# A change to a kernel

A Trainium2 kernel in raw Bass. Each change is traced through the code before it is run; then its result is given, and at the end why.

## The inputs

From the reference program:

~~~python
D_MODEL = 1024
BATCH = 1
SEQ = 512
DEPTH = 2
CHUNK = 64
N_MIXERS = 2
N_A_LAYERS = (DEPTH + 1) // 2
N_B_LAYERS = DEPTH // 2
SGU_CHUNK = 2 * CHUNK
SGU_HALF = D_MODEL
SGU_GROUPS = 16
SGU_GROUP_DIM = SGU_HALF // SGU_GROUPS
RWKV_HEAD_DIM = 64
RWKV_HEADS = D_MODEL // RWKV_HEAD_DIM
DECAY_LORA = 64
AAA_LORA = 64
GATE_LORA = 160
GN_EPS = 64e-5
N_SHIFT_MIX = 6
FFN_DIM = 2816
CONV_WIDTH = 3
RMS_EPS = 1e-6
GRID_W = 64
NORM_EPS = 1e-6
NA_HEADS = 8
NA_HEAD_DIM = 64
NA_WIDTH = NA_HEADS * NA_HEAD_DIM
NA_KH_MAX = 8
NA_KW = 16
SSD_D_INNER = D_MODEL
SSD_HEAD_DIM = 64
SSD_HEADS = SSD_D_INNER // SSD_HEAD_DIM
SSD_GROUPS = 4
SSD_STATE = 128
SSD_CONV = 4
SSD_CHUNK = 128
SSD_CONV_DIM = SSD_D_INNER + 2 * SSD_GROUPS * SSD_STATE
DT_MIN = 0.001
DT_MAX = 0.1
EVEN_SPLITS = [NA_WIDTH, 2 * NA_WIDTH, 3 * NA_WIDTH,
               3 * NA_WIDTH + SSD_D_INNER,
               3 * NA_WIDTH + SSD_D_INNER + SSD_CONV_DIM]
EVEN_MIX_WIDTH = NA_WIDTH + SSD_D_INNER
def setup_inputs(seed=0):
    out = dict(first_inputs(seed))
    for name, value in second_inputs(seed + 1).items():
        if name != "x":
            out[name + "_2"] = value
    return out
def setup_inputs(seed=0):
    import zlib
    import numpy as np
    out = dict(_drawn_inputs(seed))
    spreads = {}
    factors = {'sgu_g_v': 3.076,
     'rwkv_w1': 8.0,
     'rwkv_w2': 8.0,
     'rwkv_a1': 8.0,
     'rwkv_a2': 8.0,
     'rwkv_ln_b': 4.823,
     'na_q_norm_2': 8.0,
     'na_k_norm_2': 8.0,
     'na_rel_bias_2': 8.0,
     'ssd_conv_b_2': 5.096,
     'ssd_D_2': 7.26,
     'ssd_out_norm_2': 3.558,
     'odd_mix_norm_2': 8.0,
     'gqa_q_norm_2': 8.0,
     'gqa_k_norm_2': 8.0,
     'ffn_norm_2': 3.324}
    for name, (base, spread) in spreads.items():
        noise = np.random.default_rng([zlib.crc32(name.encode()), seed]).standard_normal(out[name].shape)
        drawn = base * np.exp(spread * noise) if base else spread * noise
        out[name] = __import__('jax').numpy.asarray(drawn.astype(out[name].dtype))
    for name, factor in factors.items():
        out[name] = (out[name] * factor).astype(out[name].dtype)
    return out
~~~

## The kernel

This version passes the check below. Parts that the changes do not touch are left out, as marked.

~~~python
from contextlib import ExitStack, contextmanager
import numpy as np
import concourse.bass as bass
from concourse import mybir
F32 = mybir.dt.float32
F32R = mybir.dt.float32r
ACT = mybir.ActivationFunctionType
ALU = mybir.AluOpType
AX = mybir.AxisListType.X
P = 128
T = 512
D = 1024
KD = D // P
CH = 128
NCH = T // CH
FFN = 2816
KF = FFN // P
HD = 64
NH = 16
R = 4
# ... lines 21 to 31 left out
def places(parts):
    at, out = 0, {}
# ... lines 34 to 39 left out
def build(nc, dram, out):
    with ExitStack() as whole:
# ... lines 42 to 46 left out
        arena = sbuf("arena", [P, 64, T])
# ... lines 48 to 53 left out
        spare = nc.alloc_sbuf_tensor_at("spare", [P, 4, T], F32, offset=high_at)
# ... lines 55 to 60 left out
        psum = whole.enter_context(nc.psum_tensor("psum", [P, 8, T], F32))
# ... lines 62 to 68 left out
        def phase(*names):
            sems = [nc.alloc_semaphore(f"{n}_{phases[0]}") for n in names]
            phases[0] += 1
            with nc.Block() as block:
                yield block, *sems
            for s in sems:
                nc.gpsimd.sem_clear(s)
                nc.release_semaphore(s)
# ... lines 77 to 95 left out
        def flat(x):
            return x.rearrange("p a t -> p (a t)")
        def span(i, n):
            return flat(arena[:, i:i + n, :])
        ORDER = ["sgu_in", "sgu_out", "up0", "down0", "rwkv_r", "rwkv_k", "rwkv_v", "rwkv_o", "up1", "down1",
# ... lines 101 to 106 left out
        class Stream:
# ... lines 108 to 115 left out
            def place(self, r):
                m, part = divmod(r, len(self.parts))
                k0, nk = self.parts[part]
                return m, k0, nk, part == len(self.parts) - 1
# ... lines 120 to 136 left out
        def load_stream(sp, name):
# ... lines 138 to 145 left out
            at = ORDER.index(name) + 1
# ... lines 147 to 150 left out
        class Inputs:
# ... lines 152 to 159 left out
            def high(self, act):
                for i in range(self.n):
                    if self.gain:
                        act.wait_ge(input_scaled, self.scaled_before + i + 1)
                    nc.scalar.activation(self.parts(i)[0], self.whole_tile(i), ACT.Copy).then_inc(input_high, 1)
# ... lines 165 to 181 left out
        def products(pe, name, rhs, taken, inputs=None):
            st = Stream(name)
            def body(g):
                for r in range(st.body):
# ... lines 186 to 189 left out
                    for k in range(nk):
# ... lines 191 to 199 left out
                        mm = nc.tensor.matmul(psum[:, m, :], ring_low[:, r % R, blk], x_high,
                                              start=False, stop=end)
                    mm.then_inc(unit_done, 1)
            loop(pe, st.groups, body)
        def split_high(act, st, g, r):
# ... lines 205 to 209 left out
            nc.scalar.activation(high_r[:, r % HIGHS, 0:nk * P], ring[:, r % R, 0:nk * P], ACT.Copy).then_inc(unit_high, 1)
# ... lines 211 to 278 left out
        def split_tiles(n, src, parts):
            with phase("high_done", "low_done") as (block, high_done, low_done):
                @block.scalar
                def _(act):
                    for i in range(n):
                        nc.scalar.activation(parts(i)[0], src(i), ACT.Copy).then_inc(high_done, 1)
# ... lines 285 to 290 left out
        def norm(src, dst, n, gather, spread, gain, scale, guard, guard_op, parts=None, squares_ready=False):
            with phase("squared", "summed", "guarded", "rooted", "inverted", "spread_done", "scaled", "high_done",
# ... lines 293 to 298 left out
                def _(act):
# ... lines 300 to 305 left out
                    for i in range(n if parts and not leave else 0):
                        act.wait_ge(scaled, i + 1)
                        nc.scalar.activation(parts(i)[0], rows[:, 2 + i % 2, :], ACT.Copy).then_inc(high_done, 1)
# ... lines 309 to 378 left out
        def copy_on(eng, dst, src):
            if eng == "vector":
                return nc.vector.tensor_copy(dst, src)
            return nc.scalar.activation(dst, src, ACT.Copy)
# ... lines 383 to 400 left out
        def conv_ffn(layer):
# ... lines 402 to 406 left out
            with phase("biased", "conv_mid", "conv_done", "gated", "multiplied", "hidden_high", "hidden_low") as \
# ... lines 408 to 449 left out
        def swiglu(layer):
            inputs = ffn_input(lambda i: col("ffn2_g", layer * KD + i))
            name = f"up{layer + 2}"
            with phase("gated", "multiplied", "taken", "hidden_high", "hidden_low") as \
# ... lines 454 to 465 left out
                def _(act):
                    def read(g, r, done):
# ... lines 468 to 471 left out
                        else:
                            nc.scalar.activation(work[:, r // 2, :], psum[:, r, :], ACT.Copy).then_inc(taken, 2)
# ... lines 474 to 486 left out
        with phase("loaded") as (block, loaded):
# ... lines 488 to 497 left out
        def sgu():
# ... lines 499 to 502 left out
            with phase("taken", "ws_loaded", "masked") as (block, taken, ws_loaded, masked):
# ... lines 504 to 511 left out
                def _(dve):
                    split_and_read(dve, "sgu_in", split_low, inputs=inputs)
                    dve.wait_ge(ws_loaded, 16)
                    nc.vector.tensor_tensor(wcv, wcv, con("le").unsqueeze(1).to_broadcast([P, NH, P]),
                                            ALU.mult).then_inc(masked, 1)
# ... lines 517 to 527 left out
            with phase("mixed", "read") as (block, mixed, read):
# ... lines 529 to 547 left out
        def rwkv():
            XN, XX, MX, RR, KK, VV, WW, AA = (8 * i for i in range(8))
# ... lines 550 to 553 left out
            lw1 = span(RR, 5)[:, 0:8 * 288].rearrange("p (k n) -> p k n", k=KD)
            w2 = span(XN, 2)
            a2 = span(XN + 2, 2)
            with phase("loaded", "shifted") as (block, loaded, shifted):
                @block.sync
                def _(sp):
                    sp.dma_start(span(RR, 5)[:, 0:8 * 288], dram["lora1"]).then_inc(loaded, 16)
# ... lines 561 to 567 left out
            def mix(which, i, to):
                return nc.vector.scalar_tensor_tensor(out=tile_of(arena, i + to), in0=tile_of(arena, i + XX),
# ... lines 570 to 579 left out
            LOW_RANK = ((1, [(0, 64, 0, ACT.Tanh)]), (4, [(64, 64, 1, ACT.Copy)]),
                        (5, [(128, 128, 2, ACT.Sigmoid), (256, 32, 3, ACT.Sigmoid)]))
            with phase("mixed", "mix_used", "kept", "cleared", "first_mixed", "mixed_high", "mixed_low") as \
                    (block, mixed, mix_used, kept, cleared, first_mixed, mixed_high, mixed_low):
                @block.vector
                def _(dve):
                    for n, (which, _) in enumerate(LOW_RANK):
                        for i in range(KD):
# ... lines 588 to 590 left out
                            if n == 0:
                                mix(0, i, AA).then_inc(first_mixed, 1)
                @block.tensor
                def _(pe):
                    for n, (which, parts) in enumerate(LOW_RANK):
                        for k in range(KD):
                            pe.wait_ge(mixed, n * KD + k + 1)
                            for at, m, row, _ in parts:
                                mm = nc.tensor.matmul(psum[0:m, row, :], lw1[:, k, at:at + m], arena[:, MX + k, :],
                                                      start=(k == 0), stop=(k == KD - 1))
                            mm.then_inc(mix_used, 1)
                @block.scalar
                def _(act):
                    for n, (which, parts) in enumerate(LOW_RANK):
                        act.wait_ge(mix_used, (n + 1) * KD)
                        for at, m, row, func in parts:
                            nc.scalar.activation(rows[0:m, row, :], psum[0:m, row, :], func).then_inc(kept, 1)
                @block.gpsimd
                def _(pool):
                    nc.gpsimd.memset(rows[HD:P, 0:2, :], 0.0).then_inc(cleared, 1)
                    pool.wait_ge(cleared, 1)
                    part(pool, VV, AA, first_mixed, mixed_high, mixed_low)
            for name, dst, high, low, ahead in (("rwkv_r", RR, VV, AA, (2, WW, MX)), ("rwkv_k", KK, WW, MX, (3, XN, AA)),
                                                ("rwkv_v", VV, XN, AA, None)):
                with phase("mixed", "mixed_high", "mixed_low", "taken") as (block, mixed, mixed_high, mixed_low, taken):
# ... lines 616 to 619 left out
                    def _(dve):
                        def mix_ahead(g, m, done):
                            which, _, to = ahead
                            mix(which, g * R + m, to).then_inc(mixed, 1)
# ... lines 624 to 628 left out
                    def _(act):
                        def read(g, m, done):
                            done()
                            nc.scalar.activation(tile_of(arena, g * R + (m + dst)), psum[:, m, :], ACT.Copy).then_inc(taken, 1)
# ... lines 633 to 638 left out
            with phase("loaded_w", "loaded_a", "cleared", "summed", "kept") as (block, loaded_w, loaded_a, cleared, summed, kept):
                @block.vector
                def _(dve):
                    for w in (w2, a2):
                        nc.vector.memset(w[HD:P, :], 0.0).then_inc(cleared, 1)
# ... lines 644 to 647 left out
                jobs = [(w2, 0, WW, "w0", m) for m in range(KD)] + [(a2, 1, AA, "a0", m) for m in range(KD)]
                @block.tensor
                def _(pe):
                    for n, (w, row, dst, bias, m) in enumerate(jobs):
                        if m == 0:
                            pe.wait_ge(loaded_a if n else loaded_w, 16)
                            pe.wait_ge(cleared, 2 if n else 1)
# ... lines 655 to 659 left out
                def _(act):
                    for n, (w, row, dst, bias, m) in enumerate(jobs):
# ... lines 662 to 664 left out
            with phase("scaled") as (block, scaled):
                @block.vector
                def _(dve):
                    for i in range(KD):
                        nc.vector.tensor_scalar(arena[:, XN + i, :], arena[:, KK + i, :], col("k_k", i), None,
# ... lines 670 to 677 left out
            with phase("tmp_done", "k_done", "rk_done", "bonus_scaled", "summed", "scanned", "mid_done", "centred", "less") as \
                    (block, tmp_done, k_done, rk_done, bonus_scaled, summed, scanned, mid_done, centred, less):
                @block.vector
                def _(dve):
                    for i in range(KD):
                        if i >= 4:
                            dve.wait_ge(k_done, i - 3)
                        nc.vector.tensor_scalar(work[:, i % 4, :], arena[:, AA + i, :], -1.0, col("k_a", i),
                                                ALU.add, ALU.mult).then_inc(tmp_done, 1)
                        for c in range(NCH):
                            s = slice(c * CH, (c + 1) * CH)
                            nc.vector.tensor_tensor_scan(arena[:, XX + i, s], con("ones"), arena[:, WW + i, s], 0.0,
                                                         ALU.mult, ALU.add).then_inc(scanned, 1)
                        dve.wait_ge(tmp_done, i + 1)
                        nc.vector.scalar_tensor_tensor(out=arena[:, KK + i, :], in0=work[:, i % 4, :], scalar=1.0,
                                                       in1=arena[:, KK + i, :], op0=ALU.add, op1=ALU.mult).then_inc(k_done, 1)
# ... lines 694 to 697 left out
                    nc.vector.tensor_tensor(sums, sums, small[:, 0:32].unsqueeze(2).to_broadcast([P, 32, CH]),
                                            ALU.subtract).then_inc(centred, 1)
                    dve.wait_ge(centred, 1)
                    nc.vector.tensor_tensor(whole_of(WW), whole_of(XX), whole_of(WW), ALU.subtract).then_inc(less, 1)
# ... lines 702 to 704 left out
                def _(pool):
                    for i in range(KD):
                        m = arena[:, MX + i, :]
                        pool.wait_ge(k_done, i + 1)
                        nc.gpsimd.tensor_tensor(m, arena[:, RR + i, :], arena[:, KK + i, :], ALU.mult).then_inc(rk_done, 1)
                @block.scalar
                def _(act):
                    for i in range(KD):
                        act.wait_ge(rk_done, i + 1)
                        nc.scalar.activation(arena[:, MX + i, :], arena[:, MX + i, :], ACT.Copy, scale=col("r_k", i)).then_inc(bonus_scaled, 1)
                @block.tensor
                def _(pe):
                    pe.wait_ge(bonus_scaled, KD)
                    for c in range(NCH):
                        for i in range(KD):
                            mm = nc.tensor.matmul(psum[:, 0, c * NH + 2 * i:c * NH + 2 * i + 2],
                                                  arena[:, MX + i, c * CH:(c + 1) * CH], con("halves", 2),
                                                  start=True, stop=True)
                    mm.then_inc(summed, 1)
            with phase("b_done", "e1", "e2", "e3", "mids", "hats", "ends", "bonus_kept") as \
                    (block, b_done, e1, e2, e3, mids, hats, ends, bonus_kept):
                @block.scalar
                def _(act):
# ... lines 728 to 730 left out
                    nc.scalar.activation(whole_of(WW), whole_of(WW), ACT.Exp, scale=-EXP_HALF).then_inc(e3, 1)
                    nc.scalar.activation(small[:, 96:128], small[:, 0:32], ACT.Exp, scale=-EXP_HALF).then_inc(mids, 1)
                @block.gpsimd
                def _(pool):
                    nc.gpsimd.tensor_tensor(whole_of(AA), whole_of(XN), whole_of(AA), ALU.mult).then_inc(b_done, 1)
                @block.vector
                def _(dve):
                    dve.wait_ge(e1, 1)
                    nc.vector.tensor_tensor(whole_of(RR), whole_of(RR), whole_of(MX), ALU.mult).then_inc(hats, 1)
# ... lines 740 to 742 left out
                    nc.vector.tensor_tensor(whole_of(KK), whole_of(KK), whole_of(XX), ALU.mult).then_inc(hats, 1)
                    dve.wait_ge(e3, 1)
                    nc.vector.scalar_tensor_tensor(out=whole_of(WW), in0=whole_of(WW), scalar=-1.0, in1=whole_of(XN),
                                                   op0=ALU.mult, op1=ALU.mult).then_inc(hats, 1)
                    dve.wait_ge(b_done, 1)
                    nc.vector.tensor_tensor(whole_of(AA), whole_of(AA), whole_of(XX), ALU.mult).then_inc(hats, 1)
                    dve.wait_ge(mids, 1)
                    dve.wait_ge(ends, 1)
                    nc.vector.tensor_tensor(scl[:, :, 0:3], end[:, :, 0:3],
                                            small[:, 96:128].rearrange("p (i c) -> p i c", c=NCH)[:, :, 1:4],
                                            ALU.mult).then_inc(ends, 1)
            vt = whole_of(MX).rearrange("p (c f) -> p c f", c=NCH)
            to_tokens(lambda j: arena[:, VV + j, :], KD, vt)
            yt = whole_of(VV).rearrange("p (c f) -> p c f", c=NCH)
            bufs = []
            for s in (XN, XX):
                w = whole_of(s)
                bufs.append(dict(
                    m=w[:, 0:2048].rearrange("p (k h t) -> p k h t", k=4, h=4),
                    x=w[:, 2048:3072].rearrange("p (k h t) -> p k h t", k=2, h=4),
                    xf=w[:, 2048:3072], lb=w[:, 3072:3584].rearrange("p (h t) -> p h t", h=4),
# ... lines 764 to 770 stand in the diff
            LEVELS, UNITS, LAST = 6, 4 * NCH, 4 * (NCH - 1)
            def per_head(ap):
# ... lines 773 to 798 stand in the diff
                        if 0 < u <= LAST:
                            pe.wait_ge(s_kept, 2 * u)
                        if c < NCH - 1:
                            for w, slot in enumerate((AA, KK)):
                                for i in range(2):
                                    tr = nc.tensor.transpose(psum[:, 5, (2 * w + i) * P:(2 * w + i + 1) * P],
                                                             arena[:, slot + i0 + i, cs], con("ident"))
                            tr.then_inc(bk_turned, 1)
                        pe.wait_ge(masked, 5 * u + 5)
                        if c:
                            pe.wait_ge(s_kept, 2 * (u - 3))
                        for j in range(4):
                            if c and j % 2 == 0:
                                nc.tensor.matmul(psum[:, 6, j * HD:(j + 2) * HD], arena[:, WW + i0 + j // 2, cs],
                                                 state[:, i0 + j // 2, :], start=True, stop=False)
                            mm = nc.tensor.matmul(psum[:, 6, j * HD:(j + 1) * HD], bufs[u % 2]["m"][:, AK, j, :],
                                                  values(u, j), start=(c == 0), stop=(c == 0 or j % 2 == 1))
                        mm.then_inc(z_done, 1)
# ... lines 817 to 819 left out
                    def corrections(u):
                        pe.wait_ge(z_kept, u + 1)
                        pe.wait_ge(xt_added, LEVELS * (u + 1))
                        for j in range(4):
                            mm = nc.tensor.matmul(psum[:, 6, 4 * HD + j * HD:4 * HD + (j + 1) * HD],
                                                  bufs[u % 2]["x"][:, 1, j, :], z[:, j * HD:(j + 1) * HD], start=True, stop=True)
                        mm.then_inc(sa_done, 1)
                    def output(u):
                        c, cs, i0 = place(u)
# ... lines 829 to 831 left out
                        for j in range(4):
                            if c and j % 2 == 0:
                                nc.tensor.matmul(psum[:, 7, j * HD:(j + 2) * HD], arena[:, RR + i0 + j // 2, cs],
                                                 state[:, i0 + j // 2, :], start=True, stop=False)
                            o = psum[:, 7, j * HD:(j + 1) * HD]
                            nc.tensor.matmul(o, bufs[u % 2]["m"][:, RB, j, :], sa[:, j * HD:(j + 1) * HD], start=(c == 0), stop=False)
                            mm = nc.tensor.matmul(o, bufs[u % 2]["m"][:, RK, j, :], values(u, j), start=False,
                                                  stop=(c == 0 or j % 2 == 1))
                        mm.then_inc(y_done, 1)
                    def change(u):
                        if u >= LAST:
                            return
                        pe.wait_ge(bk_kept, u + 1)
                        for i in range(2):
                            o = psum[:, 5, i * P:(i + 1) * P]
                            nc.tensor.matmul(o, bk[:, i * P:(i + 1) * P], sa[:, i * P:(i + 1) * P], start=True, stop=False)
                            mm = nc.tensor.matmul(o, bk[:, (2 + i) * P:(3 + i) * P], values(u, 2 * i, 2), start=False, stop=True)
                        mm.then_inc(s_done, 1)
                    def fill(u, l, late):
                        if u and l < 3:
# ... lines 852 to 860 stand in the diff
                        for l in range(LEVELS):
                            pe.wait_ge(lb_ready, LEVELS * u + l + 1)
                            if l == 0:
                                pe.wait_ge(ones_added, u + 1)
                            else:
                                pe.wait_ge(x_added, 5 * u + l)
                            for j in range(4):
                                mm = nc.tensor.matmul(psum[:, 0, j * P:(j + 1) * P], bufs[u % 2]["lb"][:, j, :],
                                                      x[:, 0, j, :], start=True, stop=True)
                            mm.then_inc(t1_done, 1)
                            fill(u, l, 0)
                            pe.wait_ge(t1_kept, LEVELS * u + l + 1)
                            if u or l:
                                pe.wait_ge(xt_added, LEVELS * u + l)
                            for which in ((1, 2) if l < 5 else (2,)):
                                for j in range(4):
                                    t1, xt = bufs[u % 2]["t1"][:, j, :], x[:, 1, j, :]
                                    lhs, rhs = (xt, t1) if which == 1 else (t1, xt)
                                    mm = nc.tensor.matmul(psum[:, which, j * P:(j + 1) * P], lhs, rhs, start=True, stop=True)
                                mm.then_inc(p_done if which == 1 else pt_done, 1)
                            fill(u, l, 1)
                    for step in (corrections_in, corrections, output):
# ... lines 883 to 899 stand in the diff
                            nc.scalar.activation(bufs[u % 2]["t1f"], psum[:, 0, :], ACT.Copy).then_inc(t1_kept, 1)
# ... lines 901 to 918 stand in the diff
                        nc.vector.tensor_copy(z, psum[:, 6, 0:4 * HD]).then_inc(z_kept, 1)
                    def keep_sa(u):
                        dve.wait_ge(sa_done, u + 1)
                        nc.vector.tensor_copy(sa, psum[:, 6, 4 * HD:8 * HD]).then_inc(sa_kept, 1)
                    def keep_y(u):
                        dve.wait_ge(y_done, u + 1)
                        q = u % 4
                        nc.vector.tensor_copy(yt[:, u // 4, q * 4 * HD:(q + 1) * 4 * HD], psum[:, 7, 0:4 * HD]).then_inc(y_kept, 1)
                    def keep_state(u):
                        if u >= LAST:
                            return
                        c, cs, i0 = place(u)
                        dve.wait_ge(s_done, u + 1)
                        dve.wait_ge(y_done, u + 1)
                        for e in range(2):
                            ps, f = slice(e * HD, (e + 1) * HD), slice(e * HD, (e + 1) * HD)
                            s0 = state[ps, i0:i0 + 2, f]
                            new = psum[ps, 5, 0:2 * P].rearrange("p (i f) -> p i f", i=2)[:, :, f]
                            sc = scl[ps, i0:i0 + 2, c:c + 1].to_broadcast([HD, 2, HD])
# ... lines 938 to 943 left out
                    def fill(u, l, late):
                        if u and l < 3:
                            step = {(0, 0): keep_z, (1, 0): keep_sa, (2, 0): keep_y, (2, 1): keep_state}.get((l, late))
                            if step:
                                step(u - 1)
                        if u + 1 < UNITS and 3 <= l and not (l == 5 and late):
                            mask(u + 1, 2 * (l - 3) + late)
                    for n in range(5):
                        mask(0, n)
                    for u in range(UNITS):
# ... lines 954 to 962 left out
                    for step in (keep_z, keep_sa, keep_y):
                        step(UNITS - 1)
                @block.gpsimd
                def _(pool):
                    def first_blocks(u):
                        b = bufs[u % 2]
                        pool.wait_ge(masked, 5 * u + 1)
                        nc.gpsimd.tensor_tensor(b["x"][:, 1], b["m"][:, AB], per_head(con("levels")), ALU.mult).then_inc(first_inv, 1)
                        pool.wait_ge(first_inv, u + 1)
                        pool.wait_ge(masked, 5 * u + 2)
                        x8 = b["xf"].rearrange("p (h t) -> p h t", h=8)
                        nc.gpsimd.tensor_tensor(x8, x8, con("ident").unsqueeze(1).to_broadcast([P, 8, P]),
                                                ALU.add).then_inc(ones_added, 1)
                    nc.gpsimd.memset(flat(spare[:, :, :]), 0.0).then_inc(cleared, 1)
                    first_blocks(0)
                    for u in range(UNITS):
                        b = bufs[u % 2]
                        for l in range(LEVELS):
                            if l:
                                pool.wait_ge(t1_done, LEVELS * u + l)
                            nc.gpsimd.tensor_tensor(b["lb"], b["m"][:, AB], per_head(con("levels", P, (l + 1) * P)),
                                                    ALU.mult).then_inc(lb_ready, 1)
                        if u + 1 < UNITS:
# ... lines 986 to 989 left out
            with phase("g2_loaded", "mean_sum", "mean_done", "less_mean", "squared", "var_sum", "var_done", "rooted",
# ... lines 991 to 999 left out
                def _(dve):
# ... lines 1001 to 1004 left out
                    nc.vector.tensor_tensor(yw, yw, m2.unsqueeze(2).to_broadcast([P, 64, HD]), ALU.subtract).then_inc(less_mean, 1)
# ... lines 1006 to 1012 left out
                    nc.vector.tensor_tensor(yw, yw, m1.unsqueeze(2).to_broadcast([P, 64, HD]), ALU.mult).then_inc(done, 1)
                @block.gpsimd
                def _(pool):
                    vw = whole_of(MX).rearrange("p (j f) -> p j f", f=HD)
                    nc.gpsimd.tensor_tensor(vw, vw, small[:, 128:192].unsqueeze(2).to_broadcast([P, 64, HD]), ALU.mult).then_inc(done, 1)
# ... lines 1018 to 1023 left out
            def take(eng, j, bank):
                i = j // 2
                if j % 2 == 0:
                    return nc.scalar.activation(arena[:, RR + i, :], bank, ACT.Identity, bias=col("ln_b", i), scale=col("ln_w", i))
                return nc.vector.tensor_copy(arena[:, KK + i, :], bank)
            transposes(2 * KD, lambda j, b: (yt, vt)[j % 2][:, b, (j // 2) * P:(j // 2 + 1) * P], take)
            with phase("summed", "gated", "added") as (block, summed, gated, added):
# ... lines 1031 to 1039 left out
                def _(dve):
                    for m in range(KD):
                        y = arena[:, RR + m, :]
                        nc.vector.tensor_tensor(y, y, arena[:, KK + m, :], ALU.add).then_inc(added, 1)
# ... lines 1044 to 1046 left out
            parts = two_parts(WW, RR)
            add_projection("rwkv_o", parts, Inputs(KD, lambda i: arena[:, RR + i, :], parts))
        def attention(units, sb, pr, pt, bias, before):
# ... lines 1050 to 1052 left out
            with phase("scored", "biased", "maxed", "negated", "expd", "turned", "pt_kept", "pv_done", "inverted",
                       "out_done", "bias_ready", "bias_loaded") as \
                    (block, scored, biased, maxed, negated, expd, turned, pt_kept, pv_done, inverted, out_done,
# ... lines 1056 to 1059 left out
                def _(pe):
                    for i in range(n + 3):
                        if i < n:
                            if i >= 4:
                                pe.wait_ge(biased if bias else expd, i - 3)
                            nc.tensor.matmul(psum[:, i % 4, :], units[i][0], units[i][1], start=True, stop=True).then_inc(scored, 1)
# ... lines 1066 to 1074 left out
                        if i >= 3:
# ... lines 1076 to 1079 left out
                            for b in range(4):
                                mm = nc.tensor.matmul(psum[:, 6 + u % 2, 0:HD], pt[u % 2][:, b * P:(b + 1) * P],
                                                      units[u][2](b), start=(b == 0), stop=(b == 3))
                            mm.then_inc(pv_done, 1)
                @block.scalar
                def _(act):
                    for i in range(n + 1):
# ... lines 1087 to 1096 left out
                        if i >= 1:
# ... lines 1098 to 1101 left out
                            nc.scalar.activation(pt[u % 2], psum[:, 4 + u % 2, :], ACT.Copy).then_inc(pt_kept, 1)
                @block.vector
                def _(dve):
                    def maximum(i):
                        dve.wait_ge(scored, i + 1)
# ... lines 1107 to 1137 left out
        def key_halves(keys, first):
            with phase("zeroed", "copied") as (block, zeroed, copied):
                @block.gpsimd
                def _(pool):
                    for n, (e, t) in enumerate(keys):
                        nc.gpsimd.memset(arena[(1 - e) * HD:(2 - e) * HD, first + n, :], 0.0).then_inc(zeroed, 1)
                @block.vector
                def _(dve):
                    for n, (e, t) in enumerate(keys):
                        ps = slice(e * HD, (e + 1) * HD)
                        nc.vector.tensor_copy(arena[ps, first + n, :], arena[ps, t, :]).then_inc(copied, 1)
        def even_in():
            XN, Q, Z, XS = 0, 8, 20, 28
# ... lines 1151 to 1158 left out
            with phase("taken", "biased", "tap0", "tap1", "tap3", "wdt_loaded", "dt_done", "dt_kept") as \
# ... lines 1160 to 1165 left out
                def _(pe):
                    products(pe, name, two_parts(XN, XNL), taken, inputs)
                    pe.wait_ge(wdt_loaded, 16)
                    for c in range(NCH):
                        for k in range(2 * KD):
                            x = two_parts(XN, XNL)(k % KD)[k // KD]
                            mm = nc.tensor.matmul(psum[:, 4, c * 32:(c + 1) * 32], x[:, c * CH:(c + 1) * CH].bitcast(F32),
                                                  wdt[:, k % KD, :], start=(k == 0), stop=(k == 2 * KD - 1))
                    mm.then_inc(dt_done, 1)
                @block.scalar
                def _(act):
                    def read_copy(g, r, done):
                        done()
                        nc.scalar.activation(tile_of(arena, g * R + (r + Q)), psum[:, r, :], ACT.Copy).then_inc(taken, 1)
# ... lines 1180 to 1188 left out
                def _(dve):
                    def read_conv(g, r, done):
# ... lines 1191 to 1196 left out
                        tap(0, slice(2, T), slice(0, T - 2), tap0)
                        dve.wait_ge(tap0, g * R + (r + 1 - 20))
                        tap(1, slice(1, T), slice(0, T - 1), tap1)
                        dve.wait_ge(tap1, g * R + (r + 1 - 20))
                        tap(3, slice(0, T - 1), slice(1, T), taken)
                    split_and_read(dve, name, split_low, groups=[(None, 0, 5), (read_conv, 5, 9)], inputs=inputs)
                    dve.wait_ge(dt_done, 1)
                    nc.vector.tensor_tensor(rows[:, 3, 0:128].rearrange("p (c h) -> p c h", c=NCH),
                                            psum[:, 4, 0:128].rearrange("p (c h) -> p c h", c=NCH),
                                            col("dt_bias", 0, 32).unsqueeze(1).to_broadcast([P, NCH, 32]),
                                            ALU.add).then_inc(dt_kept, 1)
            U, DT, AC, TM = (rows[:, 3, 128 * a:128 * (a + 1)] for a in range(4))
            with phase("silu_done", "abs_done", "exp_done", "ln_done", "dt_ready", "rate_ready", "decay_ready") as \
# ... lines 1210 to 1221 left out
                def _(dve):
# ... lines 1223 to 1227 left out
                    nc.vector.scalar_tensor_tensor(out=U.rearrange(v, c=NCH), in0=DT.rearrange(v, c=NCH), scalar=-1.0,
                                                   in1=small[:, 0:32].unsqueeze(1).to_broadcast([P, NCH, 32]),
# ... lines 1230 to 1233 left out
            with phase("summed", "totalled", "kept", "doubled", "turned", "picked", "zeroed", "high_done", "low_done", "rest",
# ... lines 1235 to 1238 left out
                def _(pe):
                    for c in range(NCH):
                        for back in range(2):
                            d = slice(c * 32 + back * 16, c * 32 + back * 16 + 16)
                            mm = nc.tensor.matmul(psum[:, 0, d], con("ge") if back else con("le"), U[:, d], start=True, stop=True)
                    mm.then_inc(summed, 1)
# ... lines 1245 to 1264 left out
                def _(act):
                    nc.scalar.activation(SUM_PARTS[64:P], vec[64:P, 0:T], ACT.Copy, scale=0.0).then_inc(zeroed, 1)
                    act.wait_ge(turned, 1)
                    nc.scalar.activation(SUM_PARTS[0:64], psum[0:64, 1, :], ACT.Copy).then_inc(high_done, 1)
# ... lines 1269 to 1273 left out
        def ssd():
            XN, Z, XS, BT, CT, XT = 0, 20, 28, 36, 40, 44
# ... lines 1276 to 1283 left out
            def masked(grp, back):
# ... lines 1285 to 1289 left out
            def heads_of(coef, tile, grp, lo, hi):
                c = coef[:, tile * 32:(tile + 1) * 32].rearrange("p (d h) -> p d h", d=2)
                return c[:, lo:hi, 4 * grp:4 * grp + 4].unsqueeze(3).to_broadcast([P, hi - lo, 4, HD])
# ... lines 1293 to 1296 left out
            UNITS = 32
            with phase("spread_done", "argued", "argued_back", "expd", "weighted", "dtx_done", "source_done", "inside_done", "y_kept",
# ... lines 1299 to 1304 left out
                def _(pe):
# ... lines 1306 to 1311 left out
                    def products_bc(grp):
                        if grp:
                            pe.wait_ge(state_kept, 2 * grp)
                        for i in range(NCH):
                            s = slice(i * P, (i + 1) * P)
                            mm = nc.tensor.matmul(psum[:, 4, s], arena[:, BT + grp, s], arena[:, CT + grp, s], start=True, stop=True)
                        mm.then_inc(bc_done, 1)
# ... lines 1319 to 1322 left out
                    def inside(u):
# ... lines 1324 to 1328 left out
                        for i in range(NCH):
                            mm = nc.tensor.matmul(psum[:, 2 + h % 2, i * HD:(i + 1) * HD], work[:, u % 4, i * P:(i + 1) * P],
                                                  dtx(u)[:, i, :], start=(back == 0 and i == 0), stop=(back == 1 and i == NCH - 1))
                        mm.then_inc(inside_done, 1)
                    def states(grp):
# ... lines 1334 to 1336 left out
                        for k in range(3):
                            if k == 2:
                                pe.wait_ge(first_kept, grp + 1)
                            for back, x in ((0, xt), (1, yt)):
                                i = 3 - k if back else k
                                mm = nc.tensor.matmul(psum[:, 4 + k % 2, back * GW:(back + 1) * GW], b_tokens[:, i * P:(i + 1) * P],
                                                      x[:, i, grp * GW:(grp + 1) * GW], start=True, stop=True)
                            mm.then_inc(state_done, 1)
                    def bring(n):
# ... lines 1346 to 1349 left out
                        for back in range(*directions(j)):
                            mm = nc.tensor.matmul(psum[:, 6 + n % 2, back * GW:(back + 1) * GW], arena[:, CT + grp, j * P:(j + 1) * P],
                                                  state_after[2 - j if back else j - 1][:, back * GW:(back + 1) * GW],
                                                  start=True, stop=True)
                        mm.then_inc(brought, 1)
# ... lines 1355 to 1435 left out
                def _(act):
                    def keep_b(grp):
# ... lines 1438 to 1440 left out
                        nc.scalar.activation(b_tokens, psum[:, 5, :], ACT.Copy).then_inc(b_kept, 1)
                    def keep(h):
                        act.wait_ge(inside_done, 2 * h + 2)
                        act.wait_ge(state_done, 3 * (h // 4 + 1))
                        nc.scalar.activation(yt[:, :, h * HD:(h + 1) * HD], psum[:, 2 + h % 2, 0:4 * HD]
                                             .rearrange("p (c f) -> p c f", c=NCH), ACT.Copy).then_inc(y_kept, 1)
# ... lines 1447 to 1457 left out
                    for u in range(UNITS):
# ... lines 1459 to 1463 left out
                        if u % 8 == 3:
# ... lines 1465 to 1467 left out
                            nc.scalar.activation(state_after[0], psum[:, 4, :], ACT.Copy).then_inc(first_kept, 1)
# ... lines 1469 to 1559 left out
        def gqa():
            XN, Q, K, V, COS, SIN, VT, OT = 0, 8, 16, 18, 20, 21, 22, 24
            inputs = rms_norm(lambda i: resid[:, i, :], None, KD, lambda i: col("odd_g", i), parts=two_parts(XN, OT),
                              squares_ready=True)
            with phase("taken", "rope_loaded") as (block, taken, rope_loaded):
# ... lines 1565 to 1573 left out
                def _(act):
                    def read(g, m, done):
                        done()
                        nc.scalar.activation(tile_of(arena, g * R + (m + Q)), psum[:, m, :], ACT.Copy).then_inc(taken, 1)
# ... lines 1578 to 1747 left out
~~~

## The check

Each version is built for the chip and then run in the instruction-level simulator with its race detector on. The run must end, and the outputs must be finite and agree with the reference within bounds. A version can fail by a data race, a semaphore race, a deadlock, NaN or inf, wrong values, a read of memory that it has not written, or a refusal by the build. The simulator fills memory that was never written with NaN and refuses most reads of bytes that still belong to an earlier tile. The race detector takes semaphore waits and drains, with what follows from them, as order. Queue order serves between TensorE's matmuls and transposes, except in the row-tile case below; on another engine it does not order a compute instruction's write after an earlier compute instruction's read, whatever the distance. It also counts as data races, when nothing orders them, two engines on one PSUM bank and 32-partition quadrant, reads included; two matmuls from different row tiles of one tiling mode into one bank and quadrant; and two Pool instructions in which different Q7 cores both read or both write the same 16 partitions, the cores being counted from each operand's start partition. A wait on an engine's compute instruction covers its earlier compute instructions. Most reads of SBUF or PSUM bytes last written under another tensor's name are refused, padding included.

## Change 1, to the kernel above

~~~diff
--- before.py
+++ after.py
@@ -764,7 +764,6 @@
                     t1=w[:, 3584:4096].rearrange("p (h t) -> p h t", h=4), t1f=w[:, 3584:4096]))
             wf = flat(work[:, :, :])
             bk, z, sa = wf[:, 0:512], wf[:, 512:768], wf[:, 768:1024]
-            padded = flat(spare[:, 0:2, :]).rearrange("p (w i e t) -> p w i e t", w=2, i=2, e=2)
             state = flat(spare[:, 2:4, :]).rearrange("p (i f) -> p i f", i=KD)
             AB, RB, AK, RK = range(4)
             KINDS = (AB, 4, RB, AK, RK)
@@ -773,26 +772,27 @@
                 return ap.unsqueeze(1).to_broadcast([P, 4, P])
             def place(u):
                 return u // 4, slice(u // 4 * CH, (u // 4 + 1) * CH), 2 * (u % 4)
-            with phase("cleared", "padded_done", "scored", "masked", "first_inv", "ones_added", "lb_ready", "t1_done", "t1_kept",
+            with phase("cleared", "scored", "masked", "first_inv", "ones_added", "lb_ready", "t1_done", "t1_kept",
                        "p_done", "pt_done", "x_added", "xt_added", "bk_turned", "bk_kept", "z_done", "z_kept", "sa_done",
                        "sa_kept", "y_done", "y_kept", "s_done", "s_added", "s_kept") as \
-                    (block, cleared, padded_done, scored, masked, first_inv, ones_added, lb_ready, t1_done, t1_kept,
+                    (block, cleared, scored, masked, first_inv, ones_added, lb_ready, t1_done, t1_kept,
                      p_done, pt_done, x_added, xt_added, bk_turned, bk_kept, z_done, z_kept, sa_done,
                      sa_kept, y_done, y_kept, s_done, s_added, s_kept):
                 @block.tensor
                 def _(pe):
                     def score(u, n):
                         c, cs, i0 = place(u)
-                        kind, job = KINDS[n], 5 * u + n
-                        if n == 0:
-                            pe.wait_ge(padded_done, 4 * (u + 1))
-                        if job >= 2:
-                            pe.wait_ge(masked, job - 1)
-                        for j in range(4):
-                            mine = padded[:, 1 if kind in (AK, RK) else 0, j // 2, j % 2, :]
-                            other = arena[:, (RR if kind in (RB, RK) else WW) + i0 + j // 2, cs]
-                            lhs, rhs = (other, mine) if kind == 4 else (mine, other)
-                            mm = nc.tensor.matmul(psum[:, 3 + job % 2, j * P:(j + 1) * P], lhs, rhs, start=True, stop=True)
+                        if u or n:
+                            pe.wait_ge(masked, 5 * u + 2 * n)
+                        for w, kind in enumerate(KINDS[2 * n:2 * n + 2]):
+                            for j in range(4):
+                                i, e = divmod(j, 2)
+                                ps = slice(e * HD, (e + 1) * HD)
+                                mine = arena[ps, (KK if kind in (AK, RK) else AA) + i0 + i, cs]
+                                other = arena[ps, (RR if kind in (RB, RK) else WW) + i0 + i, cs]
+                                lhs, rhs = (other, mine) if kind == 4 else (mine, other)
+                                at = (2 * w + i) * P
+                                mm = nc.tensor.matmul(psum[:, 3 + e, at:at + P], lhs, rhs, start=True, stop=True)
                         mm.then_inc(scored, 1)
                     def corrections_in(u):
                         c, cs, i0 = place(u)
@@ -852,9 +852,9 @@
                             step = {(0, 0): corrections_in, (1, 0): corrections, (2, 0): output, (2, 1): change}.get((l, late))
                             if step:
                                 step(u - 1)
-                        if u + 1 < UNITS and 3 <= l and not (l == 5 and late):
-                            score(u + 1, 2 * (l - 3) + late)
-                    for n in range(5):
+                        if u + 1 < UNITS and 3 <= l and not late:
+                            score(u + 1, l - 3)
+                    for n in range(3):
                         score(0, n)
                     for u in range(UNITS):
                         x = bufs[u % 2]["x"]
@@ -883,17 +883,6 @@
                         step(UNITS - 1)
                 @block.scalar
                 def _(act):
-                    def pad(u, e):
-                        c, cs, i0 = place(u)
-                        if u:
-                            act.wait_ge(scored, 5 * u)
-                        ps = slice(e * HD, (e + 1) * HD)
-                        for w, slot in enumerate((AA, KK)):
-                            nc.scalar.activation(padded[ps, w, :, e, :], arena[ps, slot + i0:slot + i0 + 2, cs],
-                                                 ACT.Copy).then_inc(padded_done, 1)
-                    act.wait_ge(cleared, 1)
-                    pad(0, 0)
-                    pad(0, 1)
                     for u in range(UNITS):
                         for l in range(LEVELS):
                             act.wait_ge(t1_done, LEVELS * u + l + 1)
@@ -901,18 +890,19 @@
                             if l == 0 and 0 < u <= LAST:
                                 act.wait_ge(bk_turned, u)
                                 nc.scalar.activation(bk, psum[:, 5, :], ACT.Copy).then_inc(bk_kept, 1)
-                            if l in (1, 2) and u + 1 < UNITS:
-                                pad(u + 1, l - 1)
                 @block.vector
                 def _(dve):
                     def mask(u, n):
-                        kind, job = KINDS[n], 5 * u + n
+                        kind = KINDS[n]
                         if n == 0 and u >= 2:
                             dve.wait_ge(y_done, u - 1)
-                        dve.wait_ge(scored, job + 1)
+                        dve.wait_ge(scored, 3 * u + n // 2 + 1)
                         by = con("pair_low") if kind == 4 else con("lt") if kind in (AB, AK) else con("le")
                         to = bufs[u % 2]["x"][:, 0] if kind == 4 else bufs[u % 2]["m"][:, kind]
-                        nc.vector.tensor_tensor(to, psum[:, 3 + job % 2, :].rearrange("p (h t) -> p h t", h=4), per_head(by),
+                        at = n % 2 * 2 * P
+                        nc.vector.tensor_tensor(to.rearrange("p (i e) t -> p e i t", e=2),
+                                                psum[:, 3:5, at:at + 2 * P].rearrange("p e (i t) -> p e i t", t=P),
+                                                by.unsqueeze(1).unsqueeze(1).to_broadcast([P, 2, 2, P]),
                                                 ALU.mult).then_inc(masked, 1)
                     def keep_z(u):
                         dve.wait_ge(z_done, u + 1)
~~~

### Trace

1. The diff, hunk by hunk.
 - Hunk 1 drops the `padded` view of `spare[:, 0:2, :]`; `state` stays on `spare[:, 2:4, :]`.
 - Hunk 2 drops the semaphore `padded_done`. It rewrites `score(u, n)`: three groups per unit instead of five kinds, operands of 64 partitions from `arena`, output in bank `3 + e` at column `(2 * w + i) * P`, a wait on `masked`, and one `scored` per group.
 - Hunk 3 changes `fill` and the prologue on TensorE: groups at l = 3, 4, 5, early only.
 - Hunk 4 removes `pad` on ScalarE, with its waits on `cleared` and `scored`.
 - Hunk 5 removes the `pad` call in ScalarE's loop and rewrites `mask`: a wait on `scored` in threes, and a read of `psum[:, 3:5, at:at + 2 * P]` through 4-D views.

2. Group contents. `KINDS` is (AB, 4, RB, AK, RK). Slices `KINDS[2 * n:2 * n + 2]` give (AB, 4), (RB, AK), (RK). The first kind has w = 0, columns 0 to 255; the second has w = 1, columns 256 to 511. In `mask`, n = 0, 2, 4 gives `at` = 0 and n = 1, 3 gives `at` = 256, while `n // 2` is 0, 0, 1, 1, 2. Each mask therefore reads the half its kind was written to. The last group leaves columns 256 to 511 alone, and no mask reads them for it.

3. Head mapping. `i, e = divmod(j, 2)` sends head j = 2i + e to bank 3 + e, column block i. The mask reads `"p e (i t) -> p e i t"` and writes `"p (i e) t -> p e i t"`, so the destination head is again 2i + e. For j = 1: bank 4, block 0, destination e = 1, i = 0, head 1. For j = 2: bank 3, block 1, destination head 2. The mask matrix is the same for all heads. The mapping is exact.

4. Values. The removed copy placed 64 partitions of one head at `padded[ps, w, :, e, :]`, the other 64 being zero from the memset, so the contraction over 128 was really over `ps`. The new operands take the same `ps` of AA or KK and of WW or RR at the same `i0 + i` and `cs`. For kind 4 the operands swap as before. The sums have the same terms.

5. Are the operands legal on TensorE? Both start at partition 0 or 64 and have 64 partitions; output is 128 partitions by 128 fp32 columns, within one bank. The Trainium skill's TensorE page lets the row position follow the operands' start partition at 0/32/64/96, and both operands agree. Legal.

6. Do the two row tiles meet in one bank? Even heads (rows 0 to 63) write only bank 3, odd heads (rows 64 to 127) only bank 4. Other printed TensorE outputs of this phase are banks 0, 1, 2, 5, 6 and 7. Within a bank all writes come from one row tile and go to disjoint columns, each `start=True, stop=True`, so a cleared has-written bit costs nothing. Closed by `psum[:, 3 + e, at:at + P]`.

7. Does `mm.then_inc(scored, 1)` cover both row tiles? The last matmul is j = 3, row tile 64. The check says a wait on an engine's compute instruction covers its earlier compute instructions, and the TensorE page says matmuls complete in program order even across tiles.

8. Bank reuse, TensorE writing against VectorE reading. Both banks are now single-buffered.
 - u = 0: group 0 has no wait; masks 0 and 1 wait `scored` 1; group 1 waits `masked` 2; masks 2 and 3 wait `scored` 2; group 2 waits `masked` 4; mask 4 waits `scored` 3.
 - u = 1: group 0 waits `masked` 5, all of unit 0; masks wait `scored` 4; group 1 waits 7, group 2 waits 9; mask 4 waits 6.
 - u = 15: groups wait 75, 77, 79; masks wait 46, 46, 47, 47, 48. The total is 48 = 3 · 16.
 Every group waits for the last reader of both banks, and every mask waits for its group, so no write overlaps a read.

9. Could the tighter lockstep deadlock? TensorE issues groups of u + 1 at l = 3, 4, 5 in the early fill. VectorE runs masks 0, 1 at l = 3, masks 2, 3 at l = 4, mask 4 at l = 5 early. TensorE at l = 4 early needs mask 1, in VectorE's l = 3 late fill; the TensorE products of l = 3 are all issued before that. At l = 5 early it needs mask 3, from VectorE's l = 4. VectorE's l = 3 early mask needs group 0, issued before the l = 3 `p_done` products. At l = 5 mask 4 needs group 2, issued before the l = 5 product. VectorE's main loop is left out, but the printed fill slots put each mask no later than the slot its group needs. `y_done` ≥ u − 1 on mask(u, 0) is met by `output(u - 2)`, issued a unit earlier. No cycle appears.

10. `cleared` loses its only printed wait. Is `state` still ordered after the Pool memset of `spare`? Formerly ScalarE waited for it and the order passed on through `padded_done`. Now Pool issues the memset, then `first_blocks(0)`, whose `ones_added` increment is a later Pool instruction. TensorE waits `pe.wait_ge(ones_added, u + 1)` at u = 0, l = 0, and a wait on an engine's compute instruction covers its earlier compute instructions; each Q7 core also takes its share in order, and completion needs all eight. The first state update runs in `keep_state(0)`, u = 1, l = 2, after `s_done` from TensorE, which is later than that wait. TensorE's own reads of `state` begin at c = 1 and wait `s_kept`. Ordered by `ones_added`.

11. Other orders that ran through `pad`. ScalarE keeps `t1_done` before copying to `t1f` and `bk_turned` before writing `bk`; the earlier readers of both (`change(u - 2)`, the level's products) are earlier TensorE instructions, so those waits cover them. TensorE still waits `t1_kept` and `bk_kept`. No printed write of AA, KK, WW or RR happens in this phase, so direct reads replace the copy safely; their producers sit in an earlier phase's block.

12. The remaining readers of `masked`: Pool's `5 * u + 1`, `5 * u + 2` and TensorE's `5 * u + 5`. `mask` still increments once per kind in the same order, so the counts stand. `cleared` is incremented and never waited on, so its clear after the block races with no wait.

13. Is the new `mask` operand legal on VectorE? Output steps are 128, 256, 1 over (2, 2, 128); PSUM steps are 512, 128, 1; the mask repeats with steps 0, 0, 1. Each has three free dimensions, and the scalar-operand page lists three 3-D patterns for the two-tensor layout; `heads_of` also builds three free dimensions. Only one input is PSUM, all are fp32, and the advanced page permits one read over several banks. The element count is 512 on every side.

14. Weighing. No fault was found. The riskiest new access is the unbuffered pair of banks 3 and 4, fed by two row tiles and read across both banks; `pe.wait_ge(masked, 5 * u + 2 * n)` with the per-`e` bank closes it. The second is the dropped wait on `cleared`, closed by `ones_added`. The left-out loop lines of VectorE and Pool carry the remaining doubt. The forecast is a pass.

Verdict before the run: it passes the check (chance of passing: 85 in 100).

### Result

The version passed the check. It also gave the right result on a Trainium2 chip.

## Why change 1 passed

A near version failed with a data race:

~~~text
PsumBankConflict: PSUM bank conflict (core 0): DVE READ(psum) and the earlier PE WRITE(psum) both use PSUM bank 3, partitions 0-31, and nothing orders them: the earlier instruction is PE instruction #2969 and engine DVE is only synchronized with PE instructions through #2966.
Prior Instruction I-5000 :  PE Matmult out=[dt.float32@psum_set+1920:[[4096, 128], [1, 128]]] in=[dt.float32@arena_set+29184:[[32768, 64], [1, 128]], dt.float32@arena_set+25088:[[32768, 64], [1, 128]]] start_tensor_calc=True stop_tensor_calc=True tile_size=(64, 128) tile_position=(0, 0) 
[cut]
~~~

From that version to this one:

~~~diff
--- before.py
+++ after.py
@@ -783,15 +783,15 @@
                     def score(u, n):
                         c, cs, i0 = place(u)
-                        kind, job = KINDS[n], 5 * u + n
-                        if job >= 2:
-                            pe.wait_ge(masked, job - 1)
-                        for j in range(4):
-                            i, e = divmod(j, 2)
-                            ps = slice(e * HD, (e + 1) * HD)
-                            mine = arena[ps, (KK if kind in (AK, RK) else AA) + i0 + i, cs]
-                            other = arena[ps, (RR if kind in (RB, RK) else WW) + i0 + i, cs]
-                            lhs, rhs = (other, mine) if kind == 4 else (mine, other)
-                            at = (2 * (job % 2) + i) * P
-                            mm = nc.tensor.matmul(psum[:, 3 + e, at:at + P], lhs, rhs, start=True, stop=True)
+                        if u or n:
+                            pe.wait_ge(masked, 5 * u + 2 * n)
+                        for w, kind in enumerate(KINDS[2 * n:2 * n + 2]):
+                            for j in range(4):
+                                i, e = divmod(j, 2)
+                                ps = slice(e * HD, (e + 1) * HD)
+                                mine = arena[ps, (KK if kind in (AK, RK) else AA) + i0 + i, cs]
+                                other = arena[ps, (RR if kind in (RB, RK) else WW) + i0 + i, cs]
+                                lhs, rhs = (other, mine) if kind == 4 else (mine, other)
+                                at = (2 * w + i) * P
+                                mm = nc.tensor.matmul(psum[:, 3 + e, at:at + P], lhs, rhs, start=True, stop=True)
                         mm.then_inc(scored, 1)
                     def corrections_in(u):
@@ -853,7 +853,7 @@
                             if step:
                                 step(u - 1)
-                        if u + 1 < UNITS and 3 <= l and not (l == 5 and late):
-                            score(u + 1, 2 * (l - 3) + late)
-                    for n in range(5):
+                        if u + 1 < UNITS and 3 <= l and not late:
+                            score(u + 1, l - 3)
+                    for n in range(3):
                         score(0, n)
                     for u in range(UNITS):
@@ -894,11 +894,11 @@
                 def _(dve):
                     def mask(u, n):
-                        kind, job = KINDS[n], 5 * u + n
+                        kind = KINDS[n]
                         if n == 0 and u >= 2:
                             dve.wait_ge(y_done, u - 1)
-                        dve.wait_ge(scored, job + 1)
+                        dve.wait_ge(scored, 3 * u + n // 2 + 1)
                         by = con("pair_low") if kind == 4 else con("lt") if kind in (AB, AK) else con("le")
                         to = bufs[u % 2]["x"][:, 0] if kind == 4 else bufs[u % 2]["m"][:, kind]
-                        at = job % 2 * 2 * P
+                        at = n % 2 * 2 * P
                         nc.vector.tensor_tensor(to.rearrange("p (i e) t -> p e i t", e=2),
                                                 psum[:, 3:5, at:at + 2 * P].rearrange("p e (i t) -> p e i t", t=P),
~~~

The riskiest place is PSUM banks 3 and 4. Heads of both `e` values now write `psum[:, 3 + e, at:at + P]`, so every score group touches both banks, and every `mask` reads both through `psum[:, 3:5, at:at + 2 * P]`. Disjoint column halves give no protection: the PSUM page of the Trainium skill, like the check, counts a conflict by bank and quadrant, not by address.

The line that holds is `pe.wait_ge(masked, 5 * u + 2 * n)`. A group is written only after all earlier masks have read, and a mask reads only after `scored` reaches `3 * u + n // 2 + 1`, so its whole group is written.

The near version waited `masked` for `job - 1`, and only from job 2 on, which let TensorE write the next kind into the other half while VectorE still read the previous one. Its message shows this: a 64-row matmul at tile position (0, 0) wrote bank 3, and VectorE, ordered only through #2966, read bank 3 with nothing ordering it after #2969. #2969 is three instructions past #2966. Its output at +1920 is bank 3, column 384, and its operands are tiles 57 and 49, so it is the j = 2 matmul of job 1 (unit 0, kind 4), which had no wait on `masked` at all.

The row tiles stay apart because `e` selects the bank as well as the partitions.

The trace in hindsight. The forecast was right. Step 8 decided it: the waits 5u, 5u + 2 and 5u + 4 and the `scored` counts up to 48 recount correctly, and step 6 closes the row-tile risk. One phrase of step 9 is false: `output(u - 2)` is not issued a unit before `mask(u, 0)`. Both belong to loop pass u - 1, the output at l = 2 and the mask at l = 3, so the wait on `y_done` is still met. Step 9 also leaned on the left-out VectorE loop lines, while the waits that step 10 rests on are printed; the pass settles the doubt about a deadlock for the simulator, and the chip run gave the right result.

To carry over. When a change makes consecutive TensorE jobs share a PSUM bank in disjoint columns, check that each job's first write waits for every earlier reader of that bank, and that each reader waits for all writes of its group; column halves do not serve as double buffers between engines.
